# A change to a kernel

A Trainium2 kernel in raw Bass. Each change is traced through the code before it is run; then its result is given, and at the end why.

## The inputs

From the reference program:

~~~python
D_MODEL = 1024
BATCH = 1
SEQ = 256
DEPTH = 2
HEAD_DIM = 64
ATT_HEADS = D_MODEL // 128
ATT_WIDTH = ATT_HEADS * HEAD_DIM
DILATED_CONFIGS = ((128, 1), (512, 4), (2048, 16))
BLOCK = 128
ROPE_THETA = 10000.0
RWKV_HEAD = 64
RWKV_HEADS = D_MODEL // 128
RWKV_WIDTH = RWKV_HEADS * RWKV_HEAD
DECAY_LORA = 64
AAA_LORA = 64
GATE_LORA = 128
RWKV_COLS = 3 * RWKV_WIDTH + DECAY_LORA + AAA_LORA + GATE_LORA
GMLP_CHUNK = 128
GMLP_GROUPS = 8
GMLP_WIDTH = D_MODEL // 2
GMLP_GROUP_DIM = GMLP_WIDTH // GMLP_GROUPS
N_BRANCH = 3
IN_COLS = 3 * ATT_WIDTH + RWKV_COLS + 2 * GMLP_WIDTH + N_BRANCH * D_MODEL
D_FF = 2816
CONV_WIDTH = 3
RMS_EPS = 1e-6
LN_EPS = 1e-5
GN_EPS = 64e-5
NSA_HEADS = 8
NSA_GROUPS = 2
NSA_HPG = NSA_HEADS // NSA_GROUPS
NSA_DH = 64
CMP_BLOCK = 32
CMP_STRIDE = 16
CMP_HIDDEN = 256
SEL_BLOCK = 64
SEL_TOPN = 16
WINDOW = 512
Q_BLOCK = 64
GLA_HEADS = 4
GLA_DK = 128
GLA_DV = 256
GLA_RANK = 16
GLA_TAU = 16.0
GLA_CHUNK = 64
REL_BUCKETS = 32
EPS = 1e-6
def setup_inputs(seed=0):
    out = dict(first_inputs(seed))
    for name, value in second_inputs(seed + 1).items():
        if name != "x":
            out[name + "_2"] = value
    return out
def setup_inputs(seed=0):
    import zlib
    import numpy as np
    out = dict(_drawn_inputs(seed))
    spreads = {}
    factors = {'rwkv_w_up': 5.965,
     'rwkv_a0': 7.378,
     'rwkv_k_k': 4.948,
     'rwkv_k_a': 3.848,
     'rwkv_gn_w': 6.13,
     'rwkv_gn_b': 8.0,
     'gmlp_ln_g': 8.0,
     'gmlp_ln_b': 44.264,
     'gmlp_b_s': 4.614,
     'ffn_conv_b': 6.586,
     'cmp_pos_k_2': 4.334,
     'gla_a_b_2': 2.988}
    for name, (base, spread) in spreads.items():
        noise = np.random.default_rng([zlib.crc32(name.encode()), seed]).standard_normal(out[name].shape)
        drawn = base * np.exp(spread * noise) if base else spread * noise
        out[name] = __import__('jax').numpy.asarray(drawn.astype(out[name].dtype))
    for name, factor in factors.items():
        out[name] = (out[name] * factor).astype(out[name].dtype)
    return out
~~~

## The kernel

This version passes the check below. Parts that the changes do not touch are left out, as marked.

~~~python
from contextlib import ExitStack, contextmanager
import numpy as np
import concourse.bass as bass
from concourse import mybir
ALU = mybir.AluOpType
ACT = mybir.ActivationFunctionType
AX = mybir.AxisListType
F32 = mybir.dt.float32
F32R = mybir.dt.float32r
P = 128
TOK = 256
NT = TOK // P
D = 1024
KD = D // P
# ... lines 15 to 31 left out
SLOTS = 2
# ... lines 33 to 72 left out
        self.sem, self.base = sem, 0
    def at(self, n):
        return self.base + n
class Steps(Signal):
# ... lines 77 to 83 left out
    def settle(self, eng):
        eng.wait_ge(self.sem, self.moving + self.base)
# ... lines 86 to 95 left out
def repeat(eng, n, unroll, step, peel=0, steps=None, per=0):
    for i in range(min(peel, n)):
        step(i, i)
    turns = (n - peel) // unroll
    done = peel
    if turns >= 2:
        with eng.Fori(0, turns) as it:
            with counted(steps, it, per * unroll):
                for j in range(unroll):
                    step(it * unroll + (peel + j), peel + j)
        if steps is not None:
            steps.base += per * unroll * (turns - 1)
        done = peel + turns * unroll
    for i in range(done, n):
        step(i, i)
class Program:
    def __init__(self, nc, ctx):
        self.nc, self.ctx, self.flags = nc, ctx, {}
        self.chunk = self.group = self.phase = self.chunks = 0
        self.pe_steps = Steps(self.sem("pe_steps"))
        self.act_steps = Steps(self.sem("act_steps"))
        self.dve_steps = Steps(self.sem("dve_steps"))
        self.pool_steps = Steps(self.sem("pool_steps"))
        self.slot_landed = [Signal(self.sem(f"slot_landed{i}")) for i in range(SLOTS)]
    def sem(self, name):
        return self.ctx.enter_context(self.nc.semaphore(name))
    def sb(self, name, shape, dtype=F32):
        return self.ctx.enter_context(self.nc.sbuf_tensor(name, shape, dtype))
    def flag(self, name):
        if name not in self.flags:
            self.flags[name] = Signal(self.sem(name))
        return self.flags[name]
    def all_flags(self):
        return [self.pe_steps, self.act_steps, self.dve_steps, self.pool_steps] + self.slot_landed + list(self.flags.values())
    def end_layer(self):
        nc = self.nc
        engines = [nc.sync, nc.tensor, nc.scalar, nc.vector, nc.gpsimd]
        for n, s in enumerate(self.all_flags()):
            engines[n % 5].sem_clear(s.sem)
            s.base = 0
        self.chunk = self.group = self.phase = 0
        nc.all_engine_barrier()
def phase_end(block, k):
    k.phase += 1
    arrived = k.flag("phase_arrived")
    def meet(eng):
        eng.drain().then_inc(arrived.sem, 1)
        eng.wait_ge(arrived.sem, 4 * k.phase)
    @block.tensor
    def _(pe):
        meet(pe)
    @block.scalar
    def _(act):
        meet(act)
    @block.vector
    def _(dve):
        meet(dve)
    @block.gpsimd
    def _(pool):
        meet(pool)
def stream(block, k, weights, n):
    k.chunks = n
    @block.sync
    def _(sp):
        split = k.flag("split_low")
        def one(i, j):
            if not isinstance(i, int) or i >= SLOTS:
                sp.wait_ge(split.sem, i + (1 - SLOTS))
            source = weights[bass.ds(i, 1)].rearrange("a p n -> (a p) n")
            sp.dma_start(k.slots[j % SLOTS][:], source).then_inc(k.slot_landed[j % SLOTS].sem, 16)
        repeat(sp, n, SLOTS, one, peel=SLOTS)
def split_high(act, k, n, parity):
    if isinstance(n, int) and n >= k.chunks:
        return
    slot = parity % SLOTS
    act.wait_ge(k.slot_landed[slot].sem, n * 8 + (16 - 8 * slot))
    if not isinstance(n, int) or n >= SLOTS:
        act.wait_ge(k.flag("slot_used").sem, n + (1 - SLOTS))
    k.nc.scalar.activation(k.high[slot][:], k.slots[slot][:], ACT.Copy).then_inc(k.flag("split_high").sem, 1)
def split_low(eng, k, n, parity):
    if isinstance(n, int) and n >= k.chunks:
        return
    slot = parity % SLOTS
    eng.wait_ge(k.flag("split_high").sem, n + 1)
    eng.tensor_tensor(k.low[slot][:], k.slots[slot][:], k.high[slot][:].bitcast(F32),
                      ALU.subtract).then_inc(k.flag("split_low").sem, 1)
def slot_wait(pe, k, n, parity, shape):
    pe.wait_ge(k.flag("split_low").sem, n + 1)
    view = lambda s: s[:, :].rearrange("p (k n) -> p k n", k=shape)
    return view(k.high[parity % SLOTS]), view(k.low[parity % SLOTS])
def split_product(k, out, lhsT, rhs, start, stop):
    (lh, ll), (rh, rl) = lhsT, rhs
    nc_matmul(k, out, lh, rh, start, False)
    nc_matmul(k, out, lh, rl, False, False)
    return nc_matmul(k, out, ll, rh, False, stop)
def bank_wait(eng, k, i, evac):
    for name in ("act_evac", "dve_evac"):
        s = k.flag(name)
        if name in evac:
            v = s.base + i - 1
            if not isinstance(i, int) or v > 0:
                eng.wait_ge(s.sem, v)
        elif isinstance(i, int) and i == 0 and s.base > 0:
            eng.wait_ge(s.sem, s.base)
def product(block, k, kind, width, groups, ktiles=KD, moving=None, stationary=None,
            act=None, dve=None, dve_per=0, unroll=2, low="vector"):
    per = ktiles // 4 if kind == "token" else 1
    first, group0 = k.chunk, k.group
    used = k.flag("slot_used")
    evac = [n for n, f in (("act_evac", act), ("dve_evac", dve)) if f]
    nk = 4 if kind == "token" else 8
    peel = 2 if group0 == 0 else 0
    @block.tensor
    def _(pe):
        def step(i, j):
            ps = k.pair[(group0 + j) % 2]
            bank_wait(pe, k, i, evac)
            for h in range(per):
                wh, wl = slot_wait(pe, k, i * per + (first + h), first + j * per + h, nk)
                if kind == "token":
                    for kt in range(4):
                        for t in range(NT):
                            last = kt == 3 and h == per - 1
                            ins = split_product(k, ps[:, t, 0:width], stationary(4 * h + kt, t, i),
                                                (wh[:, kt, :], wl[:, kt, :]), kt == 0 and h == 0, last)
                else:
                    for b in range(width // P):
                        for kt in range(8):
                            cols = slice(b * P, (b + 1) * P)
                            o = ps[:, b, 0:TOK] if act and dve else ps[:, 0, b * TOK:(b + 1) * TOK]
                            ins = split_product(k, o, (wh[:, kt, cols], wl[:, kt, cols]),
                                                moving(kt), kt == 0, kt == 7)
                ins.then_inc(used.sem, 1)
        repeat(pe, groups, unroll, step, peel=peel)
    def program(eng, fn, s, split, st, per_steps):
        def read_out(i, j):
            eng.wait_ge(used.sem, i * per + (first + per))
            fn(i, j, k.pair[(group0 + j) % 2]).then_inc(s.sem, 1)
        early = per == 1 and split is split_low
        def step(i, j):
            if fn and early and j >= 1:
                read_out(i - 1, j - 1)
            for h in range(per):
                if split:
                    split(eng, k, i * per + (first + h + 1), first + j * per + h + 1)
                if fn and not early and h == 0 and j >= 1:
                    read_out(i - 1, j - 1)
        repeat(eng, groups, unroll, step, peel=max(peel, 1), steps=st, per=per_steps)
        if fn:
            read_out(groups - 1, groups - 1)
            s.base += groups
    @block.scalar
    def _(eng):
        program(eng, act, k.flag("act_evac"), split_high, None, 0)
    @block.vector
    def _(eng):
        if dve or low == "vector":
            program(eng, dve, k.flag("dve_evac"), split_low if low == "vector" else None, k.dve_steps, dve_per)
    @block.gpsimd
    def _(eng):
        if low == "gpsimd":
            program(eng, None, None, split_low, None, 0)
    k.chunk += per * groups
    k.group += groups
def nc_matmul(k, out, lhsT, rhs, start, stop):
    return k.nc.tensor.matmul(out, lhsT, rhs, start=start, stop=stop)
def ffn_order(pairs, downs):
    out = list(pairs[0])
    for i in range(1, len(pairs)):
        out += list(pairs[i]) + [downs[i - 1]]
    return out + [downs[-1]]
def ffn(block, k, add, conv=None):
    first, group0, n = k.chunk, k.group, NF // 2
# ... lines 269 to 277 left out
    def _(pe):
# ... lines 279 to 281 left out
        def down(i, j, parity):
# ... lines 283 to 285 left out
            for kk in range(2):
                for t in range(NT):
                    tok = slice(kk * TOK + t * P, kk * TOK + (t + 1) * P)
                    hh, hl = k.hid_high[:, j % 2, tok], k.hid_low[:, j % 2, tok]
# ... lines 290 to 329 left out
    def _(dve):
        def step(i, j):
            ps = k.pair[(group0 + j) % 2]
            late = 1 if j == 0 else 2
            for h in range(1, late + 1):
                split_low(dve, k, a_at(i) + h, a_at(j) + h)
# ... lines 336 to 350 left out
            split_low(dve, k, a_at(i) + late + 1, a_at(j) + late + 1)
# ... lines 352 to 363 left out
        split_low(dve, k, first + 3 * n, first + 3 * n)
# ... lines 365 to 370 left out
    k.chunk += 3 * n
    k.group += n + 1
def turn(block, k, src, ntiles, dst=None, normed=False):
# ... lines 374 to 410 left out
def operand(block, k, src, half, free):
    high, low, used = k.flag("operand_high"), k.flag("operand_low"), k.flag("slot_used")
# ... lines 413 to 418 left out
    def _(dve):
        dve.wait_ge(high.sem, high.at(1))
        k.nc.vector.tensor_tensor(part(k.h_low), src, part(k.h_high).bitcast(F32), ALU.subtract).then_inc(low.sem, 1)
    @block.tensor
    def _(pe):
        pe.wait_ge(low.sem, low.at(1))
    high.base += 1
    low.base += 1
def rms_norm(block, k, gain, shift=None, eps=RMS_EPS, after=None):
# ... lines 428 to 473 left out
def attention(block, k, qkv, yT):
# ... lines 475 to 489 left out
    def rotate(op, steps, eng, t):
# ... lines 491 to 494 left out
        for x, second in ((0, ALU.subtract), (1, ALU.add)):
            steps.did(op(part[:, t, 0], src[:, x], cos, ALU.mult))
            steps.did(op(part[:, t, 1], src[:, 1 - x], sin, ALU.mult))
            steps.settle(eng)
            steps.did(op(dst[:, x], part[:, t, 0], part[:, t, 1], second))
            steps.settle(eng)
# ... lines 501 to 780 left out
def rwkv(block, k, zT, wide, scratch, keep, yT):
# ... lines 782 to 796 left out
    def differences(eng, lo, hi):
        eng.tensor_tensor(diff[:, lo:hi, 1:TOK], zT[:, lo:hi, 0:TOK - 1], zT[:, lo:hi, 1:TOK], ALU.subtract)
        return eng.tensor_scalar(diff[:, lo:hi, 0:1], zT[:, lo:hi, 0:1], -1.0, None, ALU.mult)
# ... lines 800 to 932 left out
    head_sum(T0f)
    @block.vector
    def _(dve):
        v.tensor_scalar(T0f, big[0], 1.0 / DH, GN_EPS, ALU.mult, ALU.add)
    phase_end(block, k)
    @block.scalar
    def _(act):
        nc.scalar.activation(T0f, T0f, ACT.Sqrt)
    phase_end(block, k)
    @block.vector
    def _(dve):
        steps.did(v.reciprocal(T0f, T0f))
        steps.settle(dve)
        steps.did(v.tensor_tensor(y, y, T0f, ALU.mult))
        steps.settle(dve)
        for b in range(NB):
            steps.did(v.tensor_scalar(flat4(y)[:, b, :], flat4(y)[:, b, :], blk("gn_w", b), blk("gn_b", b), ALU.mult, ALU.add))
        steps.settle(dve)
        steps.did(v.tensor_tensor(y, y, bonus, ALU.add))
        steps.settle(dve)
        v.tensor_tensor(yT, flat4(y), flat4(g), ALU.mult)
def flat4(x):
    return x.rearrange("p (b t) -> p b t", b=NB)
def gmlp(block, k, uv, w_s, yT, products):
    nc, v = k.nc, k.nc.vector
    steps = k.dve_steps
    ln_g, ln_b = k.ln[:, 0:WIDTH], k.ln[:, WIDTH:2 * WIDTH]
    vv = lambda t: uv[:, t, WIDTH:2 * WIDTH]
    varied, rooted, masked = k.flag("variance_ready"), k.flag("deviation_ready"), k.flag("w_s_masked")
    normed, spatial, gated = k.flag("v_normed"), k.flag("v_mixed"), k.flag("u_gated")
    @block.gpsimd
    def _(pool):
        nc.gpsimd.tensor_tensor(w_s.rearrange("p (g i) -> p g i", g=HEADS), w_s.rearrange("p (g i) -> p g i", g=HEADS),
                                k.c("upper").unsqueeze(1).to_broadcast([P, HEADS, P]), ALU.mult).then_inc(masked.sem, 1)
    @block.vector
    def _(dve):
        for t in range(NT):
            steps.did(v.tensor_reduce(k.stat[:, t:t + 1], vv(t), AX.X, ALU.add))
        steps.settle(dve)
        steps.did(v.tensor_scalar(k.stat[:, 2:4], k.stat[:, 0:2], -1.0 / WIDTH, None, ALU.mult))
        steps.settle(dve)
        for t in range(NT):
            steps.did(v.tensor_scalar(vv(t), vv(t), k.stat[:, 2 + t:3 + t], None, ALU.add))
        steps.settle(dve)
        for t in range(NT):
            steps.did(v.scalar_tensor_tensor(k.xn[:, t, 0:WIDTH], vv(t), 1.0, vv(t), ALU.mult, ALU.mult,
                                             accum_out=k.stat[:, t:t + 1]))
        steps.settle(dve)
        v.tensor_scalar(k.stat[:, 2:4], k.stat[:, 0:2], 1.0 / WIDTH, LN_EPS, ALU.mult, ALU.add).then_inc(varied.sem, 1)
    @block.scalar
    def _(act):
        act.wait_ge(varied.sem, varied.at(1))
        nc.scalar.activation(k.stat[:, 4:6], k.stat[:, 2:4], ACT.Sqrt).then_inc(rooted.sem, 1)
    @block.vector
    def _(dve):
        dve.wait_ge(rooted.sem, rooted.at(1))
        steps.did(v.reciprocal(k.stat[:, 6:8], k.stat[:, 4:6]))
        steps.settle(dve)
        for t in range(NT):
            steps.did(v.scalar_tensor_tensor(vv(t), vv(t), k.stat[:, 6 + t:7 + t], ln_g, ALU.mult, ALU.mult))
        steps.settle(dve)
        for t in range(NT):
            ins = v.tensor_tensor(vv(t), vv(t), ln_b, ALU.add)
        ins.then_inc(normed.sem, 1)
    products(0)
    @block.tensor
    def _(pe):
        pe.wait_ge(masked.sem, masked.at(1))
        pe.wait_ge(normed.sem, normed.at(1))
        for t in range(NT):
            for g in range(HEADS):
                ins = nc_matmul(k, k.bank[4 + t][:, g * 64:(g + 1) * 64], w_s[:, g * P:(g + 1) * P],
                                uv[:, t, WIDTH + g * 64:WIDTH + (g + 1) * 64], True, True)
        ins.then_inc(spatial.sem, 1)
    @block.vector
    def _(dve):
        dve.wait_ge(spatial.sem, spatial.at(1))
        for t in range(NT):
            for g in range(HEADS):
                u = uv[:, t, g * 64:(g + 1) * 64]
                ins = v.scalar_tensor_tensor(u, k.bank[4 + t][:, g * 64:(g + 1) * 64], k.col["b_s"][:, g:g + 1], u, ALU.add,
                                             ALU.mult)
        ins.then_inc(gated.sem, 1)
    products(1)
    @block.tensor
    def _(pe):
        pe.wait_ge(gated.sem, gated.at(1))
    turn(block, k, uv, NB, yT)
    for s in (varied, rooted, masked, normed, spatial, gated):
        s.base += 1
    phase_end(block, k)
def chunk_arrays():
    def tiles(m):
        return m.reshape(-1, P, m.shape[1]).transpose(1, 0, 2).reshape(P, SLOT)
    def token(m, kt=4):
        n = SLOT // kt
        return [tiles(m[r:r + kt * P, c:c + n]) for c in range(0, m.shape[1], n) for r in range(0, m.shape[0], kt * P)]
    def channel(m):
        return token(m, 8)
    def ffn(a, g, d):
        return ffn_order(list(zip(channel(a), channel(g))), [tiles(d[r:r + 2 * P]) for r in range(0, D_FF, 2 * P)])
    return token, channel, ffn
def first_stream(v, l):
    token, channel, ffn = chunk_arrays()
    w = v["w_in"][l]
    out = token(w[:, :RWKV0]) + channel(w[:, RWKV0:UV0]) + token(w[:, UV0:])
    out += [c for n in range(3) for c in token(v["w_branch"][l, n])] + token(v["w_out"][l])
    out += ffn(v["ffn_w_up"][l][:, :D_FF], v["ffn_w_up"][l][:, D_FF:], v["ffn_w_down"][l])
    return np.stack(out)
FIRST_COLS = {"c": KD, "mu": NZ, "a0": NB, "k_k": NB, "k_a": NB, "r_k": NB, "gn_w": NB, "gn_b": NB,
              "conv_w": 3 * NF, "conv_b": NF, "b_s": HEADS}
FIRST_WIDE = {"lora": WIDTH, "g_up": WIDTH, "w_s": HEADS * P}
def first_small(v, l):
    col = lambda a: a.reshape(-1, P).T
    cols = [col(v["c"][0]), col(v["rwkv_mu"][l]), col(v["rwkv_a0"][l]), col(v["rwkv_k_k"][l]), col(v["rwkv_k_a"][l]),
            col(v["rwkv_r_k"][l].reshape(-1)), col(v["rwkv_gn_w"][l]), col(v["rwkv_gn_b"][l]),
            col(v["ffn_conv_w"][l].reshape(-1)), col(v["ffn_conv_b"][l]), v["gmlp_b_s"][l].T]
    wide = [np.concatenate([v["rwkv_w_up"][l], v["rwkv_a_up"][l]]), v["rwkv_g_up"][l],
            v["gmlp_w_s"][l].transpose(2, 0, 1).reshape(P, -1)]
    rows = [v["b_ada"][l], v["rwkv_w0"][l]]
    spread = [v["norm_mix"][l], v["norm_ffn"][l], v["gmlp_ln_g"][l], v["gmlp_ln_b"][l]]
    return [np.concatenate(cols, 1), np.concatenate(wide, 1), np.concatenate(rows), np.concatenate(spread)]
def columns(tile, sizes):
    out, at = {}, 0
    for name, n in sizes.items():
        out[name] = tile[:, at:at + n]
        at += n
    return out
def modulation(block, k, weights, cact, rowb, ring, sums):
    nc, v = k.nc, k.nc.vector
    landed = [k.flag(f"ada_landed{i}") for i in range(ADA_SLOTS)]
    used, summed, copied, c_ready = k.flag("ada_used"), k.flag("ada_summed"), k.flag("ada_copied"), k.flag("c_ready")
    groups = 3
    both = lambda g: [k.big[2 * (g % 2) + half] for half in range(2)]
    @block.sync
    def _(sp):
        for n in range(groups * KD):
            if n >= ADA_SLOTS:
                sp.wait_ge(used.sem, n + 1 - ADA_SLOTS)
            sp.dma_start(ring[n % ADA_SLOTS], weights[n]).then_inc(landed[n % ADA_SLOTS].sem, 16)
    @block.vector
    def _(dve):
        dve.wait_ge(c_ready.sem, c_ready.at(1))
        for n in range(groups * KD):
            g, kt = divmod(n, KD)
            w, total, scale = ring[n % ADA_SLOTS], sums[g % 2], cact[:, kt:kt + 1]
            dve.wait_ge(landed[n % ADA_SLOTS].sem, 16 * (n // ADA_SLOTS + 1))
            if kt == 0:
                if g >= 2:
                    dve.wait_ge(summed.sem, summed.at(g - 1))
                ins = v.tensor_scalar(total, w, scale, None, ALU.mult)
                if g == 0:
                    dve.wait_ge(k.flag("small_landed").sem, k.flag("small_landed").base)
                k.dve_steps.did(ins)
                k.dve_steps.settle(dve)
                ins = v.tensor_tensor(total[0:1, :], total[0:1, :], rowb[0:1, g * SLOT:(g + 1) * SLOT], ALU.add)
            else:
                dve.wait_ge(used.sem, used.at(n))
                ins = v.scalar_tensor_tensor(total, w, scale, total, ALU.mult, ALU.add)
            ins.then_inc(used.sem, 1)
    @block.tensor
    def _(pe):
        for g in range(groups):
            pe.wait_ge(used.sem, used.at(KD * (g + 1)))
            if g >= 2:
                pe.wait_ge(copied.sem, copied.at(g - 1))
# ... lines 1099 to 1124 left out
def first_layer(block, k, A, l):
# ... lines 1126 to 1133 left out
    cact, spread = a.take(KD), a.take(2 * D)
    parts = lambda kt, t: (k.h_high[:, kt, t * P:(t + 1) * P], k.h_low[:, kt, t * P:(t + 1) * P])
    tok = lambda kt, t, i: parts(kt, t)
    row = lambda name: A[name][bass.ds(l, 1)]
    ring = [a.take(SLOT) for _ in range(ADA_SLOTS)]
    @block.scalar
    def _(act):
        act.dma_start(k.cols1[:], row("cols1").rearrange("a p n -> (a p) n")).then_inc(k.flag("cols_landed").sem, 16)
        for dst, src in ((rowb[0:1, :], row("rows1")[:, 0:6 * D]), (k.w0[0:1, :], row("rows1")[:, 6 * D:6 * D + WIDTH]),
                         (spread, row("spread1")[:, 0:2 * D].partition_broadcast(P).rearrange("p a n -> p (a n)"))):
            act.dma_start(dst, src).then_inc(small.sem, 16)
        act.wait_ge(k.flag("cols_landed").sem, 16)
        nc.scalar.activation(cact, k.col["c"], ACT.Silu).then_inc(k.flag("c_ready").sem, 1)
    small.base += 48
    last = modulation(block, k, row("ada").rearrange("a c p n -> (a c) p n"), cact, rowb, ring,
                      [yT.rearrange("p b t -> p (b t)")[:, 0:SLOT], k.xn[:, :, :].rearrange("p t n -> p (t n)")])
    stream(block, k, A["stream1"][bass.ds(l, 1)].rearrange("a c p n -> (a c) p n"), 72)
    def scale_gain(scale, n):
        @block.vector
        def _(dve):
            k.dve_steps.did(nc.vector.scalar_tensor_tensor(mod[:, scale, :], mod[:, scale, :], 1.0,
                                                           spread[:, n * D:(n + 1) * D], ALU.add, ALU.mult))
            k.dve_steps.settle(dve)
    scale_gain(1, 0)
    rms_norm(block, k, mod[:, 1, :], mod[:, 0, :], after=last)
    @block.scalar
    def _(act):
        split_high(act, k, 0, 0)
    turn(block, k, k.xn, KD, normed=True)
    @block.vector
    def _(dve):
        split_low(dve, k, 0, 0)
    phase_end(block, k)
    scale_gain(4, 1)
    a.at = body
    att = a.take(NT, 3 * WIDTH)
    product(block, k, "token", 512, 3, stationary=tok,
            act=lambda i, j, ps: nc.scalar.copy(att[:, 0, i * 512:(i + 1) * 512], ps[:, 0, :]),
            dve=lambda i, j, ps: nc.vector.tensor_copy(att[:, 1, i * 512:(i + 1) * 512], ps[:, 1, :]))
    phase_end(block, k)
    attention(block, k, att, yT)
    k.yT = yT
    a.at = body
    AR = mod[:, 0:2, :].rearrange("p m n -> p (m n)").rearrange("p (b x t) -> p b x t", b=NB, x=2)
    BT, KT = a.take(NB, TOK), a.take(NB, TOK)
    g, bonus = (yT[:, n * NB:(n + 1) * NB, :].rearrange("p b t -> p (b t)") for n in (2, 1))
    k.tok_at = a.at
    Btok, Ktok, Vtok = (a.take(NT, WIDTH) for _ in range(3))
    y = a.take(D)
    S, W, U, ends = a.take(2, NB, 64), a.take(WIDTH), a.take(WIDTH), a.take(NB, NCH)
    k.gram_at = a.at
    zT = a.take(NZ, TOK)
    lora = a.take(2 * WIDTH)
    scratch = [a.take(D), a.take(D), a.take(D), a.take(2 * TOK)]
    assert k.gram_at + 7 * D <= a.size
    @block.scalar
    def _(act):
        act.dma_start(lora, row("wide1")[:, :, 0:2 * WIDTH].rearrange("a p n -> (a p) n")).then_inc(small.sem, 16)
    small.base += 16
    zcopy = lambda f: lambda i, j, ps: f(zT[:, 2 * i:2 * i + 2, :].rearrange("p b t -> p (b t)"), ps[:, 0, :])
    product(block, k, "channel", 256, NZ // 2, moving=k.h_parts, unroll=8, act=zcopy(nc.scalar.copy))
    @block.tensor
    def _(pe):
        pe.wait_ge(small.sem, small.base)
    phase_end(block, k)
    rwkv(block, k, zT, lora, scratch, (AR, BT, KT, g, bonus, Btok, Ktok, Vtok, y, S, W, U, ends), yT[:, NB:2 * NB, :])
    a.at = body
    uv = a.take(NT, 2 * WIDTH)
    w_s, k.ln = a.take(HEADS * P), a.take(2 * WIDTH)
    @block.scalar
    def _(act):
        act.dma_start(k.ln, row("spread1")[:, 2 * D:2 * D + 2 * WIDTH].partition_broadcast(P).rearrange("p a n -> p (a n)")
                      ).then_inc(small.sem, 16)
        act.dma_start(w_s, row("wide1")[:, :, 2 * WIDTH:].rearrange("a p n -> (a p) n")).then_inc(small.sem, 16)
        act.wait_ge(small.sem, small.base + 32)
    small.base += 32
    both = token_out_dyn
    product(block, k, "token", 512, 2, stationary=tok, low="gpsimd",
            act=both(lambda o, i: nc.scalar.activation(o, i, ACT.Gelu_apprx_tanh), uv))
    phase_end(block, k)
# ... lines 1214 to 1220 stand in the diff
    done = k.chunk
    operand(block, k, y4(0), 0, done)
    operand(block, k, y4(1), 1, done)
    for n in range(3):
        product(block, k, "token", 512, 2, ktiles=4, stationary=lambda kt, t, i, n=n: parts(4 * (n % 2) + kt, t),
                dve=both(lambda o, i: nc.vector.tensor_tensor(o, o, i, ALU.mult), gates[:, :, n * D:(n + 1) * D]))
        if n == 0:
            operand(block, k, y4(2), 0, k.chunk)
    phase_end(block, k)
    def merge(op, steps, eng, t):
        for n in (1, 2):
            steps.did(op(gates[:, t, 0:D], gates[:, t, 0:D], gates[:, t, n * D:(n + 1) * D], ALU.add))
            steps.settle(eng)
    @block.vector
    def _(dve):
        merge(nc.vector.tensor_tensor, k.dve_steps, dve, 0)
    @block.gpsimd
    def _(pool):
        merge(nc.gpsimd.tensor_tensor, k.pool_steps, pool, 1)
    phase_end(block, k)
    turn(block, k, gates, KD)
    phase_end(block, k)
    product(block, k, "token", 512, 2, stationary=tok, dve=lambda i, j, ps: gated_add(k, i, ps, mod[:, 2, :]))
    phase_end(block, k)
    rms_norm(block, k, mod[:, 4, :], mod[:, 3, :])
    turn(block, k, k.xn, KD, normed=True)
    phase_end(block, k)
    a.at = body
    k.ffn_act, k.ffn_conv = a.take(2, 512), a.take(2, 512)
    ffn(block, k, lambda dve, half, ps: gated_add(k, half, ps, mod[:, 5, :]),
        conv=(k.col["conv_w"].rearrange("p (j b) -> p j b", j=3), k.col["conv_b"]))
    phase_end(block, k)
def gated_add(k, i, ps, gate):
    cols = slice(i * 512, (i + 1) * 512)
    for t in range(NT):
        k.dve_steps.did(k.nc.vector.tensor_tensor(k.xn[:, t, cols], ps[:, t, :], gate[:, cols], ALU.mult))
    k.dve_steps.settle(k.nc.vector)
    for t in range(NT):
        ins = k.nc.vector.tensor_tensor(k.x[:, t, cols], k.x[:, t, cols], k.xn[:, t, cols], ALU.add)
    return ins
def mod_flat(k):
    return k.arena.tile[:, 0:6 * D]
def second_stream(v, l):
    token, channel, ffn = chunk_arrays()
    w = v["w_in_2"][l]
    out = ffn(v["ffn1_w_gate_2"][l], v["ffn1_w_up_2"][l], v["ffn1_w_down_2"][l])
    out += channel(w[:, :S_GA]) + token(v["cmp_k_w1_2"][l], 8) + token(v["cmp_v_w1_2"][l], 8)
    out += channel(w[:, S_QB:S_VB]) + token(w[:, S_VB:S_AL]) + token(w[:, S_RB:])
    out += token(v["w_branch_nsa_2"][l]) + token(v["w_branch_gla_2"][l]) + token(v["w_out_2"][l])
    out += ffn(v["ffn2_w_gate_2"][l], v["ffn2_w_up_2"][l], v["ffn2_w_down_2"][l])
    return np.stack(out)
SECOND_COLS = {"pos_k": 16, "pos_v": 16, "w_small": KD * SMALL, "w2_k": 2 * DH, "w2_v": 2 * DH}
def second_small(v, l):
    pos = lambda p: p.reshape(16, 2, DH).transpose(1, 2, 0).reshape(P, 16)
    tiles = lambda m: m.reshape(-1, P, m.shape[1]).transpose(1, 0, 2).reshape(P, -1)
    w = v["w_in_2"][l]
    cols = [pos(v["cmp_pos_k_2"][l]), pos(v["cmp_pos_v_2"][l]),
            tiles(np.concatenate([w[:, S_AL:S_RB], np.zeros((D, GATE_AT - 16), np.float32), w[:, S_GA:S_QB]], 1)), tiles(v["cmp_k_w2_2"][l]),
            tiles(v["cmp_v_w2_2"][l])]
    rows = [v["gla_a_b_2"][l]]
    spread = [v["ffn1_norm_2"][l], v["mix_norm_2"][l], v["ffn2_norm_2"][l], v["gla_out_norm_2"][l]]
    return [np.concatenate(cols, 1), v["gla_a_w2_2"][l], np.concatenate(rows), np.concatenate(spread)]
def distance_lines(block, k, A, nc):
    a = k.arena
    a.at = 0
    table, onehot, cols, line = a.take(HEADS), a.take(TOK), a.take(HEADS, P), a.take(HEADS, 512)
    loaded, v = k.flag("table_landed"), nc.vector
    @block.vector
    def _(dve):
        dve.wait_ge(loaded.sem, 32)
        for h in range(HEADS):
            v.tensor_scalar(cols[0:32, h, :], k.c("ones")[0:32, :], table[0:32, h:h + 1], None, ALU.mult)
        v.memset(line[:, :, TOK:512], NEG)
    phase_end(block, k)
    @block.tensor
    def _(pe):
        for h in range(HEADS):
            nc_matmul(k, k.bank[h][:, 0:TOK], cols[0:32, h, :], onehot[0:32, :], True, True)
    phase_end(block, k)
    @block.vector
# ... lines 1301 to 1323 left out
def compress(block, k, pairs, keysT, values):
# ... lines 1325 to 1329 left out
    first = k.chunk
# ... lines 1331 to 1368 left out
    def _(dve):
        for c in range(first + 1, first + 5):
            split_low(dve, k, c, c)
    k.chunk += 4
# ... lines 1373 to 1539 left out
def gla(block, k, tok, a, alT, gain, oT):
# ... lines 1541 to 1555 left out
    def by_channel(dst, scale):
        product(block, k, "channel", 256, 2, moving=k.h_parts, unroll=4,
# ... lines 1558 to 1590 left out
    product(block, k, "token", 512, 2, stationary=tok, dve=by_token(nc.vector.tensor_copy, vb))
# ... lines 1592 to 1608 left out
    product(block, k, "token", 512, 2, stationary=tok,
# ... lines 1610 to 1686 left out
def second_layer(block, k, A, l):
# ... lines 1688 to 1692 left out
    tok = lambda kt, t, i: parts(kt, t)
# ... lines 1694 to 1723 left out
    def feed_forward(n):
        a.at = body
        norm(n)
        if n == 0:
# ... lines 1728 to 1731 left out
            def _(dve):
                split_low(dve, k, 0, 0)
        turn(block, k, k.xn, KD, normed=True)
# ... lines 1735 to 1754 left out
    turn(block, k, k.xn, KD, normed=True)
# ... lines 1756 to 1760 left out
    product(block, k, "channel", 256, 2, moving=k.h_parts, unroll=4,
# ... lines 1762 to 1770 left out
    product(block, k, "channel", 256, 1, moving=k.h_parts, act=split_pairs)
# ... lines 1772 to 1778 left out
    for n in range(2):
        product(block, k, "channel", 256, 1, moving=k.h_parts, act=both_halves(keys[:, n]),
# ... lines 1781 to 1814 left out
    gla(block, k, tok, a, alT, out_norm, obT)
    a.at = mixers
    gm = a.take(NT, 2 * D)
    product(block, k, "token", 512, 4, stationary=tok,
# ... lines 1819 to 1821 left out
    operand(block, k, oT, 0, k.chunk)
    operand(block, k, obT[:, 0:4, :], 1, k.chunk)
    product(block, k, "token", 512, 2, ktiles=4, stationary=tok, dve=token_out(mul, gm[:, :, 0:D]))
    operand(block, k, obT[:, 4:8, :], 0, k.chunk)
    product(block, k, "token", 512, 2, stationary=lambda kt, t, i: parts((kt + 4) % 8, t),
# ... lines 1827 to 1837 left out
    product(block, k, "token", 512, 2, stationary=tok, dve=lambda i, j, ps: scaled_add(k, i, ps, 1.0))
    phase_end(block, k)
    feed_forward(2)
    assert k.chunk == 105, k.chunk
# ... lines 1842 to 1852 left out
def build(nc, A, O, dump=None):
    with ExitStack() as ctx:
# ... lines 1855 to 1863 left out
        k.high = [k.sb(f"high{i}", [P, SLOT], F32R) for i in range(SLOTS)]
        k.low = [k.sb(f"low{i}", [P, SLOT], F32R) for i in range(SLOTS)]
        k.h_parts = lambda kt: (k.h_high[:, kt, :], k.h_low[:, kt, :])
        k.slots = [k.sb(f"slot{i}", [P, SLOT]) for i in range(SLOTS)]
# ... lines 1868 to 1954 left out
~~~

## The check

Each version is built for the chip and then run in the instruction-level simulator with its race detector on. The run must end, and the outputs must be finite and agree with the reference within bounds. A version can fail by a data race, a semaphore race, a deadlock, NaN or inf, wrong values, a read of memory that it has not written, or a refusal by the build. The simulator fills memory that was never written with NaN and refuses most reads of bytes that still belong to an earlier tile.

## Change 1, to the kernel above

~~~diff
--- before.py
+++ after.py
@@ -1214,7 +1214,7 @@
     gates = a.take(NT, 3 * D)
     def gate_product(n):
         half = gates[:, :, n * 1536:(n + 1) * 1536]
-        product(block, k, "token", 512, 3, stationary=tok, low="gpsimd",
+        product(block, k, "token", 512, 3, stationary=tok, low=("gpsimd", "vector")[n],
                 act=both(lambda o, i: nc.scalar.activation(o, i, ACT.Sigmoid), half))
     gmlp(block, k, uv, w_s, yT[:, 2 * NB:, :], gate_product)
     y4 = lambda n: yT[:, n * NB:(n + 1) * NB, :]
~~~

### Trace

1. The diff has one hunk: in `gate_product`, `low="gpsimd"` becomes `low=("gpsimd", "vector")[n]`. Gate product 0 keeps `split_low` on the Pool queue; gate product 1 moves it to the Vector queue. Touched: `k.low[0..1]` (written), `k.slots[0..1]` and `k.high[0..1]` (read), semaphores `split_high` (waited) and `split_low` (incremented). No shape, tile or PSUM bank changes.

2. Chunk numbers. The first-layer products take: attention 3 groups × 2 = 0..5; channel 7 × 1 = 6..12; Gelu 2 × 2 = 13..16; gate 0, 3 × 2 = 17..22; gate 1 = 23..28. Adding 6 branch, 4 output and 33 ffn chunks to 29 gives 72, the count passed to `stream`. With group0 nonzero and three groups, `turns` is 1 in `repeat` for every engine, so all steps are static.

3. Who splits which chunk? `split(eng, k, i * per + (first + h + 1), ...)` runs one chunk ahead. Gate 0 on Pool, first = 17: chunks 18, 19, 20, 21, 22, 23. Gate 1 on Vector, first = 23: chunks 24..29. Each chunk is split exactly once, so `split_low` reaches the right total. Chunk 29 serves the following branch product, whose default is also "vector", so the far end of the hand-over is consistent.

4. Is the operation legal on Vector? `eng.tensor_tensor(k.low[slot][:], k.slots[slot][:], k.high[slot][:].bitcast(F32), ALU.subtract)` uses only SBUF tiles over all 128 partitions, the form Vector runs in the attention product. In `program` for gate 1 on Vector, `dve` is None, so `fn` is None and no `read_out` or evacuation increment appears. `per_steps` is 0, so `dve_steps` is untouched. That closes legality and step counts.

5. Can Vector deadlock? Before products(1) Vector waits on `spatial`, produced by the tensor queue after gate 0's last matmul. That matmul needs split 22, done by Pool. Vector then issues the gating operations and reaches split 24. The tensor engine in gate 1 first needs chunk 23, from Pool. No cycle appears.

6. Is Pool's split 23 ordered before Vector's split 24? Both end in `.then_inc(k.flag("split_low").sem, 1)`, now from two queues. Vector's waits, followed backwards:
 - `spatial`: the tensor queue has passed `slot_wait` up to chunk 22, that is `split_low >= 23`. This covers splits 0..22, not 23.
 - `split_high >= 25`: the scalar queue has run `split_high(24)`. That waited `slot_landed[0] >= 24*8+16 = 208`, and the DMA of chunk 24 waited `split_low >= 24 + (1 - 2) = 23`, again splits 0..22 only. It also waited `slot_used >= 23`, matmuls of chunks 0..22.
 - `masked`, incremented by Pool, precedes all of gate 0 in Pool's queue, so it says nothing of split 23.
 No path from completion of split 23 reaches Vector.

7. Does anything else join the queues there? `phase_end` drains tensor, scalar, vector and gpsimd, but inside `gmlp` it stands only after `products(1)` and `turn`. Between `products(0)` and `products(1)` there is none. Earlier, the Gelu product and gate 0 both use Pool, and a `phase_end` lies between them. The Trainium skill's overview says engines are independent and synchronise only through semaphores, so the queues give no order here.

8. Consequence. For chunk 23 the tensor queue executes `pe.wait_ge(k.flag("split_low").sem, n + 1)`, that is `>= 24`. The count stands at 23 after split 22. Either Pool's increment for 23 or Vector's for 24 can bring it to 24. If Vector's arrives first, the matmul reads `low[1]` while Pool may still be writing it. Likewise SP's DMA of chunk 25 waits `split_low >= 24` and could overwrite `slots[1]` under Pool's read. Before the change one in-order queue made the count name the chunk; now it does not.

9. Would real timing hide it? Split 23 needs only `split_high(23)`, which needs `slot_used >= 22`, while split 24 follows `slot_used >= 23` plus the spatial matmuls and gating work. Pool will likely finish first, so values could come out right. The ambiguity remains for a detector that follows ordering, not timing. Later splits 25..29 are all on Vector; split 25's DMA only repeats the same ambiguous wait.

10. Weighing. The certain defect is a `split_low` wait of 24 that increments from two unordered engines can meet. Data races on `low[1]` and `slots[1]` are its possible consequences, and wrong values need unlikely timing. The forecast is a semaphore race, reported at the hand-over from gate 0 to gate 1.

Verdict before the run: it fails with a semaphore race (chance of passing: 7 in 100).

### Result

The version failed with a semaphore race.

~~~text
SemaphoreRace: DVE (I-3453) increments semaphore 119:split_low from 24 to 25 and is not ordered after SP (I-10823)'s wait for it >= 24, which can be met by Pool (I-3225) (incremented it to 24) and also by this update: on hardware the wait may pass after either.
~~~

## Trying a fix

Steps 6 and 8 found it: Pool (I-3225) brings `split_low` to 24 with split 23, DVE (I-3453) brings it to 25 with split 24, and SP (I-10823) waits for 24 before chunk 25's DMA. Vector needs a wait on Pool's last split at the hand-over.

~~~diff
--- before.py
+++ after.py
@@ -1215,4 +1215,9 @@
     def gate_product(n):
         half = gates[:, :, n * 1536:(n + 1) * 1536]
+        if n == 1:
+            ready = k.chunk + 1
+            @block.vector
+            def _(dve):
+                dve.wait_ge(k.flag("split_low").sem, ready)
         product(block, k, "token", 512, 3, stationary=tok, low=("gpsimd", "vector")[n],
                 act=both(lambda o, i: nc.scalar.activation(o, i, ACT.Sigmoid), half))
~~~

With `k.chunk` at 23, Vector waits for 24, so its increment to 25 follows every increment that the waits of SP and tensor for 24 count. Pool's split 23 needs `split_high` of 24 and `slot_used` of 22, neither dependent on Vector's gate 1 splits, so no cycle arises. Slot reuse stays guarded by `slot_used`. The main remaining risk is an effect in the left-out lines of `turn`; it looks small. Chance of passing: 93 in 100.

The patched version passed the check.

The pass confirms that Vector's wait for Pool's last split cures the hand-over; the patched version was not run on a chip. It gives up only the freedom of Vector's split 24 to overtake Pool's split 23, and gate product 1 stays on Vector. "Slot reuse stays guarded by `slot_used`" is too broad: that holds for `high` and `low`, while SP's reload of `slots` waits on `split_low`.

## Why change 1 failed

A count names a chunk only while the increments arrive in chunk order. For a wait for at least a count, an increment that the wait did not count is safe if it is ordered after that wait, or after the increments that the wait counted. That is the checker's rule; the overview page of the Trainium skill gives its ground, that engines run in parallel and synchronise only through semaphores.

In the passing kernel both gate products split on Pool, and the drains of `phase_end` at the end of `gmlp` precede Vector's next split.

Results on a chip could be wrong: chunk 25 could overwrite `slots[1]` while Pool reads it, and chunk 23's matmul could read an unfinished `low[1]`. That is not run.

The trace in hindsight. The forecast was right. Step 6 decided it, by following each Vector wait back and finding splits 0 to 22 covered but not 23; step 8 then named the wait of 24 and SP's DMA of chunk 25. The deciding counts recompute: 24*8+16 = 208, 24-1 = 23, 23-1 = 22, and 6+7+4+12+6+4+33 = 72. Step 7's "there is none" between the products holds in the printed `gmlp`. Step 9's doubt is settled: Pool did reach 24 first in this run, yet the checker objected. In the patched version Vector's `split_low` wait of 24 closes the `low[1]` and `slots[1]` hazards of step 8.

To carry over. When work that increments a shared counting semaphore moves to another engine midway, check, for each wait that the old engine's increments are meant to meet, that the new engine's first increment is ordered after that wait or after the increments that the wait counts; waits on other semaphores may stop one step short.
